# A change to a kernel

A Trainium2 kernel in raw Bass. Each change is traced through the code before it is run; then its result is given, and at the end why.

## The inputs

From the reference program:

~~~python
D_MODEL = 1024
BATCH = 1
SEQ = 256
DEPTH = 2
GRID_W = 64
CTX_LEN = 256
D_MIX = 1024
HEAD_DIM = 64
EPS = 1e-6
A_GROUPS = 4
A_WIDTH = A_GROUPS * HEAD_DIM
CHUNK = 128
B_HEADS = 8
B_KV_HEADS = 2
B_GROUP = B_HEADS // B_KV_HEADS
B_WIDTH = B_HEADS * HEAD_DIM
B_KV_WIDTH = B_KV_HEADS * HEAD_DIM
Q_BLOCK = 128
ATTN_SCALE = HEAD_DIM ** -0.5
ROPE_THETA = 10000.0
HALF_ROT = HEAD_DIM // 2
ROPE_FREQS = HALF_ROT // 2
C_HEADS = 4
C_WIDTH = C_HEADS * HEAD_DIM
M_CHUNK = 128
F_BIAS_LO = 3.0
F_BIAS_HI = 6.0
SPLIT_SIZES = (A_WIDTH, A_WIDTH, A_WIDTH,
               B_WIDTH, B_KV_WIDTH, B_KV_WIDTH, B_WIDTH,
               C_WIDTH, C_WIDTH, C_WIDTH, C_WIDTH, C_WIDTH, 4 * C_HEADS)
D_IN = 3 * A_WIDTH + 2 * B_WIDTH + 2 * B_KV_WIDTH + 5 * C_WIDTH + 4 * C_HEADS
N_MIXERS = 2
N_A_LAYERS = (DEPTH + 1) // 2
N_B_LAYERS = DEPTH // 2
ATTN_SCALE_2 = HEAD_DIM ** -0.5
A_DILATED = ((128, 1), (512, 4), (2048, 16))
A_N_GROUPS = 3
B_HEADS_2 = D_MODEL // HEAD_DIM
def setup_inputs(seed=0):
    out = dict(first_inputs(seed))
    for name, value in second_inputs(seed + 1).items():
        if name != "x":
            out[name + "_2"] = value
    return out
def setup_inputs(seed=0):
    import zlib
    import numpy as np
    out = dict(_drawn_inputs(seed))
    spreads = {}
    factors = {'b_ada': 4.506,
     'g_norm': 5.502,
     'b_s': 8.0,
     'g_q': 8.0,
     'g_k': 8.0,
     'g_head': 8.0,
     'norm_mix_2': 8.0,
     'norm_ffn_2': 4.813,
     'rel_bias_2': 4.696,
     'a_q_norm_2': 8.0,
     'a_k_norm_2': 8.0,
     'b_f_bias_2': 8.0,
     'b_q_norm_2': 8.0,
     'b_k_norm_2': 8.0,
     'router_group_b_2': 7.751,
     'router_expert_b_2': 8.0}
    for name, (base, spread) in spreads.items():
        noise = np.random.default_rng([zlib.crc32(name.encode()), seed]).standard_normal(out[name].shape)
        drawn = base * np.exp(spread * noise) if base else spread * noise
        out[name] = __import__('jax').numpy.asarray(drawn.astype(out[name].dtype))
    for name, factor in factors.items():
        out[name] = (out[name] * factor).astype(out[name].dtype)
    return out
~~~

## The kernel

This version passes the check below. Parts that the changes do not touch are left out, as marked.

~~~python
from contextlib import ExitStack
import numpy as np
import concourse.bass as bass
from concourse import mybir
F32 = mybir.dt.float32
F32R = mybir.dt.float32r
ALU = mybir.AluOpType
ACT = mybir.ActivationFunctionType
AX = mybir.AxisListType
D = 1024
KB = D // 128
T = 4
# ... lines 13 to 19 left out
D_IN = 3344
AU, AV, AZ, BQ, BK, BV, BZ, CQ, CK, CV, CO, CZ, CG = 0, 256, 512, 768, 1280, 1408, 1536, 2048, 2304, 2560, 2816, 3072, 3328
RING = 6
SLOT = 2048
GELU = 0.7978845608028654
N_EXP = 16
CONV = 3
FF = 256
PLACES = ((0,), (0, 1), (1,), (1,))
EXPERTS = [(s, e) for e in range(4) for s in (1, 0, 2, 3)]
MOE_UNITS = [(x, t) for x, (s, _) in enumerate(EXPERTS) for t in PLACES[s]]
MOE_ITEMS = [(0, 0), (0, 1)] + [it for x in range(1, N_EXP) for it in ((x, 0), (x, 1), (x - 1, 2))] + [(N_EXP - 1, 2)]
R_HOT, R_G16, R_LOGITS = 72, 192, 256
CHUNKS = [(3072, 3344), (1024, 1536), (512, 1024), (0, 512), (2048, 2560), (2560, 3072), (1536, 2048)]
CTX_LAST = [(3328, 3344), (1280, 1536), None, None, (2304, 2560), (2560, 2816), None]
VC, VCC, VC2, VG, VNM, VNF, VBS = 0, 8, 16, 24, 40, 56, 72
NVA = 80
K_ID, K_J, K_U, K_L, K_MU, K_ML, K_ONE, K_COS, K_SIN, K_W4, K_EPS, K_D1, K_D2, K_D3, K_H, K_SIDES, K_SUM = \
    0, 128, 256, 384, 512, 640, 768, 896, 1024, 1152, 1156, 1157, 1165, 1168, 1192, 1208, 1210
NK = 1230
# ... lines 40 to 46 stand in the diff
def max_steps(group):
    t0, blocks, _ = group
    return [(t, a) for t in range(2) for a in range(2)] if blocks == 4 else [(None, a) for a in range(2)]
def ring_items():
    items = []
    def chunk(kind, layer, lo, hi):
        for half in range(2):
            items.append((kind, layer, lo, hi, half))
# ... lines 55 to 57 left out
    for n in range(len(CHUNKS)):
        if n + 1 < len(CHUNKS):
            items.append(("win", 0, *CHUNKS[n + 1], 0))
        for kind, layer, c in MODS_BEHIND[0].get(n, ()):
            chunk(kind, layer, c * 512, c * 512 + 512)
        if n + 1 < len(CHUNKS):
            items.append(("win", 0, *CHUNKS[n + 1], 1))
    for c in MODS_DURING[0]:
# ... lines 66 to 75 stand in the diff
        chunk("wout", 1, n * 512, n * 512 + 512)
    for half in range(2):
# ... lines 78 to 94 left out
def build(nc, A, out):
    es = ExitStack()
    with es:
        def sb(name, cols, rows=128):
# ... lines 99 to 104 left out
        XT = sb("XT", KB * 512).rearrange("p (k n) -> p k n", k=KB)
        p_at = nc.sbuf_base
# ... lines 107 to 116 left out
        def split(name, cols, at):
            return nc.alloc_sbuf_tensor_at(name, [128, cols], F32R, offset=at)[:, :]
# ... lines 119 to 127 left out
        K = sb("K", NK)
        VA, VB, VD = sb("VA", NVA), sb("VB", 48), sb("VD", 96)
        vrows = Qf[:, 4000:4384]
        silu_c = sb("silu_c", 40)
        M1 = sb("M1", 96).rearrange("p (l s j) -> p l s j", l=2, s=2)
        M2 = sb("M2", 96).rearrange("p (l j) -> p l j", l=2)
        A1 = sb("A1", 32).rearrange("p (l s j) -> p l s j", l=2, s=2)
# ... lines 135 to 157 left out
        WH = split("WH", 4 * 512, gr_at).rearrange("p (c n) -> p c n", c=4)
        WL = split("WL", RING * SLOT, ring_at).rearrange("p (c n) -> p c n", c=RING)
        XH = split("XH", KB * 512, q_at).rearrange("p (k n) -> p k n", k=KB)
        XL = split("XL", KB * 512, xt_at).rearrange("p (k n) -> p k n", k=KB)
        YP = split("YP", 2 * KB * 256, xt_at).rearrange("p (s k n) -> p s k n", s=2, k=KB)
        ps = es.enter_context(nc.psum_tensor("ps", [128, 4096], F32))[:, :]
        hankel = nc.dram_tensor("hankel", [2, 3, 48, HANKEL], F32).ap()
        def bank(b, lo=0, hi=512):
            return ps[:, b * 512 + lo:b * 512 + hi]
# ... lines 167 to 184 left out
        gtmp = sm(64)
# ... lines 186 to 192 left out
        def S(name):
            if name not in sem:
                sem[name] = es.enter_context(nc.semaphore(name))
            return sem[name]
# ... lines 197 to 199 left out
        items = ring_items()
        for name in ("const_in", "rows_in", "rows_late", "x_in", "oh_in", "chain_dve", "chain_act", "pe_freed", "dve_freed",
                     "vec_T", "vec_cols", "silu_e", "silu_done", "ada_sums", "ada_cols", "mods_done",
                     "sq_sum", "xs", "xs_T", "xt_act", "xt_dve", "proj", "evict", "a2d", "d2a", "p2d", "d2p",
                     "p2a", "a2p", "row_scores", "row_max", "row_sum", "row_log", "max_rows", "max_T", "shift_rows", "scores", "probs",
# ... lines 205 to 211 stand in the diff
        class Count:
            def __init__(self):
                self.n = {}
            def up(self, name, k=1):
                self.n[name] = self.n.get(name, 0) + k
                return self.n[name]
# ... lines 218 to 220 left out
        for it in items:
            flat += [it + item for item in MOE_ITEMS] if it[0] == "moe" else [it]
        index = {}
        for n, it in enumerate(flat):
            index[it] = n
        def slot(n):
            return ring[:, (n % RING) * SLOT:(n % RING + 1) * SLOT]
        def item_ready(eng, n):
            eng.wait_ge(full[n % RING], 16 * fills[n])
        fills, per_slot = [], [0] * RING
        for n, it in enumerate(flat):
            per_slot[n % RING] += 2 if it[0] == "moe" and it[3] < 2 else 1
            fills.append(per_slot[n % RING])
        def dma_item(sp, n):
            it = flat[n]
            s = full[n % RING]
            if it[0] == "bwf":
                src = A["b_w_in_2"][0, :, 3072:3088].rearrange("(k p) n -> p k n", p=128)
# ... lines 239 to 254 stand in the diff
            if kind == "ada2":
                dve_items += 1
                released.append(("dve_freed", dve_items))
                continue
# ... lines 259 to 268 stand in the diff
                    units_at[n] = units
# ... lines 270 to 279 left out
                tiles = T if kind == "wout" and it[1] == 0 else 2
                released.append(("outp", outs + tiles - 1 if it[2] == 0 else outs))
                continue
            else:
                released.append(("w_lo", 48 * it[1] + MOE_ITEMS.index(it[2:4]) + 1))
                continue
            released.append(("proj", units))
# ... lines 287 to 295 stand in the diff
            return acc[:, a % 2, a // 2 % 2, :]
        def ada_cols_at(a):
            return bank(7 - a % 2 if a < 4 else 7, 8 * a, 8 * a + 8)
# ... lines 299 to 311 left out
        def _(sp):
            def free(n):
                for s_, value in used(n):
                    sp.wait_ge(s_, value)
# ... lines 316 to 340 left out
            sp.dma_start(K, A["consts"]).then_inc(S("const_in"), 16)
            while n < len(flat):
# ... lines 343 to 352 left out
                _, layer, x, part = flat[n]
                s, e = EXPERTS[x]
                free(n - RING)
                if (x, part) == (0, 0):
                    sp.wait_ge(S("groups"), layer + 1)
# ... lines 358 to 399 left out
        def block_weights(kind, l, chunks, k, n):
            lo = chunks[n][1]
# ... lines 402 to 415 stand in the diff
        SHIFT1 = [split(f"SHIFT1_{n}", 512, p_at + 4 * (2 * n * D_IN + AV)) for n in range(2)]
# ... lines 417 to 436 left out
        def pool_block2(pool):
# ... lines 438 to 448 left out
            nc.gpsimd.tensor_copy(jrev, K[:, K_J:K_J + 128]).then_inc(S("rounded"), 1)
# ... lines 450 to 462 left out
            nc.gpsimd.tensor_copy(rounded[:, 128:384], K[:, K_MU:K_MU + 256]).then_inc(S("rounded"), 1)
            nc.gpsimd.tensor_copy(both, K[:, K_H:K_H + 16]).then_inc(S("rounded"), 1)
        def act_block2(act, c, link, norm, transposed_rows, evict, from_dve, rstd_small, exponentials, row_sums, row_logs, gate_rows_out, s_):
            def split_x(n, half):
                act.wait_ge(S("xt_act"), 4 * n + 2 * half - 2)
                act.wait_ge(S("xt_dve"), 4 * n + 2 * half - 2)
# ... lines 469 to 647 left out
                        ops = ada_ops("ada2", 1, mod[n // 3])
# ... lines 649 to 832 left out
                ops = (op for ch in chunks for op in ada_ops("ada2", 1, ch))
# ... lines 834 to 1226 left out
        def rows(ap, n):
            return ap.unsqueeze(1).to_broadcast([ap.shape[0], n] + list(ap.shape[1:]))
# ... lines 1229 to 1245 left out
        def _(pool):
            nc.gpsimd.memset(RELB[32:33, :], NEG).then_inc(S("chain_pool"), 1)
            pool.dma_start(RELB[0:32, :], A["rel_bias_2"]).then_inc(S("rel_in"), 16)
# ... lines 1249 to 1253 left out
                           Qf[0:48, 0:6 * HANKEL].rearrange("c (g j) -> c g j", g=6)).then_inc(S("hk_out"), 16)
            pool.wait_ge(S("hk_out"), 16)
# ... lines 1256 to 1266 stand in the diff
            high(0)
            for q in range(56):
# ... lines 1269 to 1275 stand in the diff
                for half, w in enumerate((CQ, CV)):
                    pool.wait_ge(S("bz_tanh"), 2 * l + half + 1)
                    e, x = P[:, tiles, w:w + 256], P[:, tiles, BZ + 256 * half:BZ + 256 * half + 256]
                    nc.gpsimd.tensor_scalar(e, e, 0.5, 0.5, ALU.mult, ALU.add).then_inc(S("chain_pool"), 1)
                    chained += 1
                    pool.wait_ge(S("chain_pool"), chained)
                    nc.gpsimd.tensor_tensor(x, x, e, ALU.mult).then_inc(S("bz_silu"), 1)
# ... lines 1283 to 1290 left out
        def _(act):
# ... lines 1292 to 1315 left out
            act.dma_start(Pf[0:33, 5000:5000 + 3 * HANKEL], A["bucket_onehot"]).then_inc(S("oh_in"), 16)
# ... lines 1317 to 1321 left out
            s_.activation(silu_c[:, 0:24], VA[:, 0:24], ACT.Tanh, scale=0.5).then_inc(S("silu_e"), 1)
            def roots_ready():
                link(s_.activation(warm, eps, ACT.Sqrt))
            def first_rows():
                for t in range(T):
                    act.wait_ge(S(f"x_in_{t}"), 16)
                    link(s_.activation(XS[:, t, :], X[:, t, :], ACT.Square, accum_out=ss[:, t:t + 1]))
                s_.activation(rstd, ss, ACT.Sqrt, scale=1.0 / D, bias=eps).then_inc(S("a2d"), 1)
                from_dve()
                for t in range(T):
                    s_.activation(XS[:, t, :], X[:, t, :], ACT.Identity, scale=rstd[:, t:t + 1]
                                  ).then_inc(S("xs"), 1)
            def normalized_rows(tiles):
                roots_ready()
                for t in tiles:
                    act.wait_ge(S("x_tile"), c.up("x_tile"))
                    link(s_.activation(XS[:, t, :], X[:, t, :], ACT.Square, accum_out=ss[:, t:t + 1]))
                    s_.activation(rstd[:, t:t + 1], ss[:, t:t + 1], ACT.Sqrt, scale=1.0 / D, bias=eps
                                  ).then_inc(S("a2d"), 1)
                    from_dve()
                    s_.activation(XS[:, t, :], X[:, t, :], ACT.Identity, scale=rstd[:, t:t + 1]
                                  ).then_inc(S("xs"), 1)
            def twice_normalized_rows():
                roots_ready()
                for t in LAT:
# ... lines 1347 to 1357 left out
                    s_.activation(XS[:, t, :], y, ACT.Identity, scale=rstd[:, t:t + 1]).then_inc(S("xs"), 1)
            def norm(tiles, scale, shift, mods=0, dst=None):
                normalized_rows(tiles)
                if mods:
                    act.wait_ge(S("mods_done"), mods)
                transposed_rows(tiles, scale, shift, dst)
# ... lines 1364 to 1366 left out
            def transposed_block(k, tiles, scale, shift, dst=None):
                act.wait_ge(S("xs_T"), c.up("xs_T", 2) - 1)
                for s in ((0, 1) if len(tiles) == 4 else (0,)):
                    lo, hi = (256, 512) if s == 0 else (0, 256)
# ... lines 1371 to 1382 stand in the diff
                high(0)
                high(1)
                for k in (2, 4, 6):
                    if k + 2 < KB:
                        transposed_block(k + 2, range(T), scale, shift)
                    high(k)
                    high(k + 1)
            def evict(dst, src):
                u = c.up("evict") - 1
                act.wait_ge(S("proj"), u + 1)
                s_.activation(dst, src(bank(u % 4)), ACT.Copy).then_inc(S("evict"), 1)
            def from_dve():
                act.wait_ge(S("d2a"), c.up("d2a"))
            def tanh(dst, src, scale=0.5):
                s_.activation(dst, src, ACT.Tanh, scale=scale).then_inc(S("a2d"), 1)
            def rstd_small(dst, src, n):
                from_dve()
                s_.activation(dst, src, ACT.Sqrt, scale=1.0 / n, bias=eps).then_inc(S("a2d"), 1)
# ... lines 1401 to 1442 left out
            def attention_block1(l, logs):
                steps = row_steps(l)
                units = sum(blocks for _, blocks, _ in GROUPS[l])
# ... lines 1446 to 1457 left out
                for u in range(units):
# ... lines 1459 to 1464 left out
                    for q, h in logs[each * u:each * u + each]:
                        z = ZM[:, q, 128 * h:128 * h + 128]
                        s_.activation(z, z, ACT.Exp, bias=NMT[:, 4 * q + h:4 * q + h + 1]).then_inc(S("zm_exp"), 1)
            def block1(l):
# ... lines 1469 to 1483 stand in the diff
                    evict(QT[:, a, L[0] * 128:512], lambda b: b[:, L[0] * 128:512])
# ... lines 1485 to 1489 left out
                act.wait_ge(S("evict"), c.at("evict"))
                for half, w in enumerate((CQ, CV)):
                    s_.activation(P[:, L[0]:T, w:w + 256], P[:, L[0]:T, BZ + 256 * half:BZ + 256 * half + 256],
                                  ACT.Tanh, scale=0.5).then_inc(S("bz_tanh"), 1)
                attention_block1(l, [(q, h) for q in range(8) if q % 4 >= 2 or l == 0 for h in range(4)])
                for n in range(len(mlstm_units(l))):
# ... lines 1496 to 1498 left out
                    s_.activation(E[:, n % 2, 0:512], bank(4 + n % 2), ACT.Copy).then_inc(S("z_T_sb"), 1)
                if l == 1:
                    act.dma_start(GF, b128(A["g_final"])).then_inc(S("gf_in"), 16)
# ... lines 1502 to 1515 left out
        def _(dve):
# ... lines 1517 to 1521 left out
            def to(name, ins):
                ins.then_inc(S(name), 1)
                dve.wait_ge(S(name), c.up(name))
            def tt(out_, a, b, op):
                return v.tensor_tensor(out_, a, b, op)
# ... lines 1527 to 1546 left out
            def ada_ops(kind, l, ch):
                b_ = c.up("ada_dve") % 2
                sides = ((0, 0), (1, 8)) if kind == "ada" else ((0, 16),)
# ... lines 1550 to 1566 left out
            def ada(kind, l, ch):
                for _ in ada_ops(kind, l, ch):
                    pass
                ada_cols()
                a = c.up("ada") - 1
                pending.append((kind, l, ch, a, bank(6 + a % 2, 0, 8)))
            def ada_cols():
                if pending:
                    kind, l, ch, a, b = pending.pop()
                    dve.wait_ge(S("ada_cols"), a + 1)
                    src = b.rearrange("p (s j) -> p s j", s=2)
                    if kind == "ada":
                        link(tt(M1[:, l, :, 4 * ch:4 * ch + 4], src,
                                rows(VB[:, l * 24 + 4 * ch:l * 24 + 4 * ch + 4], 2), ALU.add))
# ... lines 1581 to 1595 stand in the diff
                if kind == "ada":
                    for s in range(2):
                        ins = v.scalar_tensor_tensor(A1[:, l, s, :], M1[:, l, s, 8:16], 1.0,
                                                     VA[:, VG + 8 * l:VG + 8 * l + 8], ALU.add, ALU.mult)
                        if s == 0:
                            link(ins)
                else:
                    for s, (at, col) in enumerate(((VNM, 8), (VNF, 32))):
                        ins = v.scalar_tensor_tensor(A2[:, l, s, :], M2[:, l, col:col + 8], 1.0,
                                                     VA[:, at + 8 * l:at + 8 * l + 8], ALU.add, ALU.mult)
                        if s == 0:
                            link(ins)
                to("mods_done", ins)
# ... lines 1609 to 1612 left out
            def norm(tiles, scale, shift, dst=None):
                for k in range(1, KB, 2):
                    transposed_block(k, tiles, scale, shift, dst)
            def transposed_block(k, tiles, scale, shift, dst=None):
                dve.wait_ge(S("xs_T"), c.up("xs_T", 2))
                for s in ((0, 1) if len(tiles) == 4 else (0,)):
                    lo, hi = (256, 512) if s == 0 else (0, 256)
# ... lines 1620 to 1628 stand in the diff
                low(0)
                low(1)
                for k in (2, 4, 6):
                    if k + 2 < KB:
                        transposed_block(k + 3, range(T), scale, shift)
                    low(k)
                    low(k + 1)
# ... lines 1636 to 1756 left out
                ops = (op for ch in chunks for op in ada_ops("ada2", 0, ch))
# ... lines 1758 to 1826 left out
            def twice_inverted(t):
# ... lines 1828 to 1836 left out
                link(v.reciprocal(rstd[:, t - 2:t - 1], rstd[:, t - 2:t - 1]))
# ... lines 1838 to 1862 stand in the diff
                        link(ts(GQK[:, :, 0:64], GQK[:, :, 0:64], 0.125))
# ... lines 1864 to 1869 stand in the diff
                link(v.tensor_copy(BB, bank(7, 0, 64)))
                to("d2p", tt(Z, LI, BB[:, 0:32], ALU.subtract))
                from_pe()
                to("d2p", v.tensor_copy(Ef[:, 0:512], bank(4)))
# ... lines 1874 to 1913 left out
                dve.wait_ge(S("zm_exp"), 32 + 16 * l)
                dve.wait_ge(S("bz_silu"), 2 * l + 2)
# ... lines 1916 to 1961 left out
            def mlstm(l):
                units = mlstm_units(l)
# ... lines 1964 to 1995 left out
                for n in range(len(units) + 2):
# ... lines 1997 to 2000 left out
                    if n >= 2:
# ... lines 2002 to 2008 stand in the diff
                link(v.tensor_copy(hi.bitcast(F32R), bank(g, 0, HANKEL)[0:48, :]))
                ins = tt(lo.bitcast(F32R), bank(g, 0, HANKEL)[0:48, :], hi, ALU.subtract)
                if g < 2:
                    link(ins)
# ... lines 2013 to 2021 stand in the diff
            dve_block2(dve, c, invert_rstd, link, to, tt, ts, from_act, from_pe, ada_ops, ada_cols, pending, mods, norm, row_max, split_max, columns_of, out_proj, v)
        @block.tensor
        def _(pe):
# ... lines 2025 to 2035 left out
            def ada(sides, to=None):
                a, n = c.up("ada") - 1, c.up("ada_dve")
                pe.wait_ge(S("dve_freed"), 2 * n)
                to = bank(6 + a % 2, 0, 8) if to is None else to
                for s in range(sides):
                    for j in range(4):
# ... lines 2042 to 2051 stand in the diff
                        ins = mm(ada_rows_at(a)[32 * k:32 * k + 32, :], silu_c[:, 4 * half + k:4 * half + k + 32], w[:, k, :],
                                 start=(half == 0), stop=(half == 1))
                    ins.then_inc(S("ada_used"), 1)
            def ada_row_cols(chunks):
# ... lines 2056 to 2067 stand in the diff
                    for t in tiles:
                        if k == 0:
                            pe.wait_ge(S("xs"), c.up("xs"))
                        ins = tp(bank(k, 128 * t, 128 * t + 128), XS[:, t, 128 * k:128 * k + 128])
                    ins.then_inc(S("xs_T"), 1)
                if k == KB - 1:
                    c.up("xt_act", 4)
                    c.up("xt_dve", 4)
                    pe.wait_ge(S("xt_act"), 2)
                    pe.wait_ge(S("xt_dve"), 2)
            def norm_by_tile(tiles):
# ... lines 2079 to 2092 left out
                pe.wait_ge(S("xt_act"), c.up("xt_act", 4))
                pe.wait_ge(S("xt_dve"), c.up("xt_dve", 4))
            def unit(fill):
                u = c.up("proj") - 1
                if u >= 4:
                    pe.wait_ge(S("evict"), u - 3)
                fill(bank(u % 4)).then_inc(S("proj"), 1)
            def project(b, t, its, lo, hi, width, kk=4, lhs=lambda kb, t: XT[:, kb, 128 * t:128 * t + 128], blocks=range(KB)):
                for half, n in enumerate(its):
                    item_ready(pe, n)
                    w = slot(n)[:, 0:kk * width].rearrange("p (k n) -> p k n", k=kk)
                    for k in range(kk):
                        if half * kk + k not in blocks:
                            continue
# ... lines 2107 to 2128 stand in the diff
                        ins.then_inc(S("win_used"), 1)
            def from_dve(n=1):
                pe.wait_ge(S("d2p"), c.up("d2p", n))
# ... lines 2132 to 2146 left out
            def attention_block1(l):
                groups, chunks = GROUPS[l], MODS_DURING[l]
                units = [(g, kb) for g, (_, blocks, _) in enumerate(groups) for kb in range(blocks)]
                steps = row_steps(l)
                def step(n):
                    g, t, a = steps[n]
                    t0, blocks, kv = groups[g]
# ... lines 2154 to 2160 left out
                def transposed_scores(u):
                    g, kb = units[u]
                    t0, _, kv = groups[g]
# ... lines 2164 to 2170 left out
                def values(u):
                    g, kb = units[u]
                    _, blocks, kv = groups[g]
# ... lines 2174 to 2228 left out
            def mlstm(l):
                units, done = mlstm_units(l), 8 * l
# ... lines 2231 to 2234 left out
                def queries_by_keys(n):
                    cols, _, _, _, _ = tile_and_rows(n)
# ... lines 2237 to 2243 left out
                def transposed(n):
                    cols, _, q, d, j = tile_and_rows(n)
# ... lines 2246 to 2258 left out
                def numerators(n):
                    _, t, _, _, _ = tile_and_rows(n)
# ... lines 2261 to 2282 left out
            def block1(l):
                L = list(range(T)) if l == 0 else list(LAT)
                n = len(L)
                pe.wait_ge(S("mods_done"), l + 1)
                if l == 0:
                    norm(range(T), range(6, KB))
# ... lines 2289 to 2310 stand in the diff
                mm(bank(7, 32, 64), ones, LF, start=True, stop=True).then_inc(S("p2d"), 1)
# ... lines 2312 to 2340 left out
                pe.wait_ge(S("evict"), c.at("proj"))
# ... lines 2342 to 2344 left out
                pe.wait_ge(S("bz_silu"), 2 * l + 2)
# ... lines 2346 to 2352 left out
                def y_blocks(kbs):
                    from_dve()
                    for kb in kbs:
                        unit(lambda b: [tp(b[:, 128 * t:128 * t + 128], P[:, t, YB[kb]:YB[kb] + 128]) for t in L][-1])
                y_blocks((0, 1))
# ... lines 2358 to 2378 stand in the diff
            pe_block2(pe, c, mm, tp, ada, norm_by_tile, unit, project, from_dve, head, max_rows_transposed, row_bank, gate_rows, out_proj, gate_sets)
# ... lines 2380 to 2392 left out
        for half, at in ((0, s // 64), (1, s % 64)):
# ... lines 2394 to 2426 left out
def kernel(**inputs):
# ... lines 2428 to 2432 left out
    A = {n: nc.dram_tensor("in_" + n, a.shape, F32, kind="ExternalInput").ap() for n, a in arrays.items()}
# ... lines 2434 to 2437 left out
~~~

## The check

Each version is built for the chip and then run in the instruction-level simulator with its race detector on. The run must end, and the outputs must be finite and agree with the reference within bounds. A version can fail by a data race, a semaphore race, a deadlock, NaN or inf, wrong values, a read of memory that it has not written, or a refusal by the build. The simulator fills memory that was never written with NaN and refuses most reads of bytes that still belong to an earlier tile.

## Change 1, to the kernel above

~~~diff
--- before.py
+++ after.py
@@ -40,7 +40,7 @@
 HANKEL = 384
 DILATION = ((128, 1), (512, 4), (2048, 16))
 MODS_BEHIND = ({0: (('ada', 0, 4), ('ada', 0, 5)), 1: (('ada', 1, 0),), 2: (('ada', 1, 1), ('ada', 1, 2)), 3: (('ada', 1, 3),), 4: (('ada', 1, 4), ('ada', 1, 5))},
-               {0: (('ada2', 0, 3),), 1: (('ada2', 0, 4),), 2: (('ada2', 0, 5),), 3: (('ada2', 0, 6),), 4: (('ada2', 0, 7),), 5: (('ada2', 0, 8),), 6: (('ada2', 0, 9),)})
+               {0: (('ada3', 0, 3),), 1: (('ada3', 0, 4), ('ada3', 0, 5)), 2: (('ada3', 0, 6),), 3: (('ada3', 0, 7), ('ada3', 0, 8)), 4: (('ada3', 0, 9),)})
 MODS_DURING = ((0, 1, 2), (10, 11))
 GROUPS = ([(2, 4, 0), (2, 4, 1), (0, 2, 0), (0, 2, 1)], [(2, 4, 0), (2, 4, 1)])
 UNITS_BLOCK1 = 20
@@ -66,10 +66,14 @@
         chunk("ada2", 0, c * 512, c * 512 + 512)
     for n in range(2):
         chunk("wout", 0, n * 512, n * 512 + 512)
-    for n, (lo, hi) in enumerate(CHUNKS):
-        chunk("win", 1, lo, hi)
+    chunk("win", 1, *CHUNKS[0])
+    for n in range(len(CHUNKS)):
+        if n + 1 < len(CHUNKS):
+            items.append(("win", 1, *CHUNKS[n + 1], 0))
         for kind, layer, c in MODS_BEHIND[1].get(n, ()):
             chunk(kind, layer, c * 512, c * 512 + 512)
+        if n + 1 < len(CHUNKS):
+            items.append(("win", 1, *CHUNKS[n + 1], 1))
     for c in MODS_DURING[1]:
         chunk("ada2", 0, c * 512, c * 512 + 512)
     for n in range(2):
@@ -205,7 +209,7 @@
                      "pv", "o_used", "ones_in", "rounded", "gate_rows", "gate_rows_sb", "yT", "yT_act", "yT_dve", "outp", "hk_ps", "hk_sb", "hk_out", "hk_in",
                      "moe_gu", "moe_exp", "moe_hid", "moe_T", "moe_hT", "w_hi", "w_lo", "w_used", "h_lo", "x_hi", "x_lo",
                      "out_done", "chain_pool", "gf_in", "rel_in", "moe_dve", "vec_in", "ada_used", "ada_rows_sb", "ada_sums_done", "ada_cols0", "x_in_0", "x_in_1", "x_in_2", "x_in_3",
-                     "bz_tanh", "bz_silu", "zm_exp", "b_hi", "b_lo", "b_used", "y_hi", "y_lo", "gains", "xt_hi", "xt_lo", "win_lo", "win_used",
+                     "bz_tanh", "bz_silu", "zm_exp", "b_hi", "b_lo", "b_used", "y_hi", "y_lo", "gains", "xt_hi", "xt_lo", "win_hi", "win_lo", "win_lo1", "win_used",
                      "groups", "perm_T", "perm_T_sb", "px", "px_act", "px_dve", "lf_abs", "lf_ln", "lf", "cums", "cums_sb", "x_tile", "gained", "moe_y", "yg", "y_rows", "logits_T", "logits_sb",
                      "args_exp", "vw", "kv", "states", "qk", "z", "z_T", "z_T_sb", "from_state", "inter", "num", "num_used"):
             S(name)
@@ -239,16 +243,16 @@
                 dst = slot(n)[:, 0:KB * 16].rearrange("p (k n) -> p k n", k=KB)
             else:
                 kind, layer, lo, hi, half = it
-                w = A[{"ada": "w_ada", "ada2": "w_ada_2", "win": "w_in", "wout": "w_out", "awin": "a_w_in_2",
+                w = A[{"ada": "w_ada", "ada2": "w_ada_2", "ada3": "w_ada_2", "win": "w_in", "wout": "w_out", "awin": "a_w_in_2",
                        "awout": "a_w_out_2", "bwin": "b_w_in_2", "bwout": "b_w_out_2"}[kind]]
                 src = w[layer, half * 512:half * 512 + 512, lo:hi].rearrange("(k p) n -> p k n", p=128)
                 dst = slot(n)[:, 0:4 * (hi - lo)].rearrange("p (k n) -> p k n", k=4)
             sp.dma_start(dst, src).then_inc(s, 16)
         released, units, outs, dve_items, ada_items, mixed = [], 0, 0, 0, 0, 0
-        units_at = {}
+        units_at, chunk_units = {}, {}
         for n, it in enumerate(flat):
             kind = it[0]
-            if kind == "ada":
+            if kind in ("ada", "ada3"):
                 ada_items += 1
                 released.append(("ada_used", ada_items))
                 continue
@@ -259,10 +263,11 @@
             first = len(it) < 5 or it[4] == 0
             if kind == "win":
                 if first:
-                    units += T if it[1] == 0 or CTX_LAST[CHUNKS.index(it[2:4])] else 2
-                    if it[1] == 0:
-                        released.append(("win_used", 7 * CHUNKS.index(it[2:4]) + 4))
-                        continue
+                    ch = CHUNKS.index(it[2:4])
+                    units += T if it[1] == 0 or CTX_LAST[ch] else 2
+                    chunk_units[it[1], ch] = units
+                    released.append(("win_used", 49 * it[1] + 7 * ch + 4))
+                    continue
             elif kind in ("awin", "bwin"):
                 if first:
                     units += 2
@@ -287,9 +292,9 @@
         def used(n):
             r = released[n]
             return [(S(name), value) for name, value in (r if isinstance(r, list) else [r])]
-        ADA_ORDER = [(0, ch) for ch in range(4)] + [it[1:] for n in range(7) for it in MODS_BEHIND[0].get(n, ())]
-        def ada_index(l, ch):
-            return ADA_ORDER.index((l, ch))
+        ADA_ORDER = [("ada", 0, ch) for ch in range(4)] + [it for l in range(2) for n in range(7) for it in MODS_BEHIND[l].get(n, ())]
+        def ada_index(kind, l, ch):
+            return ADA_ORDER.index((kind, l, ch))
         def ada_rows_at(a):
             return bank(3 + a % 3) if a < 4 else bank(4 + a % 3)
         def ada_copy_at(a):
@@ -402,14 +407,19 @@
             it = index[(kind, l, lo, lo + 512, k // 4)]
             return slot(it)[:, 512 * (k % 4):512 * (k % 4) + 512], it
         rounded = split("rounded", 400, p_at + 4 * 12672)
-        def win_block(q):
+        PR = split("PR", 2 * D_IN, p_at)
+        HIGH2 = [WH[:, n] for n in range(4)] + [PR[:, D_IN * t + at:D_IN * t + at + 512] for t in range(2) for at in (AU, AZ, BZ, CO)]
+        HIGHS = ([WH[:, n] for n in range(4)], HIGH2)
+        def win_block(l, q):
             lo, hi = CHUNKS[q // 8]
             w, k = hi - lo, q % 8
-            it = index[("win", 0, lo, hi, k // 4)]
+            it = index[("win", l, lo, hi, k // 4)]
             cols = slice((k % 4) * w, (k % 4) * w + w)
-            return it, slot(it)[:, cols], WH[:, q % 4, 0:w], WL[:, it % RING, cols]
-        def win_block_used(q):
-            return ("win_used", 7 * (q // 8) + q % 8 + 1) if q % 8 < 7 else ("proj", T * (q // 8 + 1))
+            return it, slot(it)[:, cols], HIGHS[l][q % len(HIGHS[l])][:, 0:w], WL[:, it % RING, cols]
+        def win_block_used(l, q):
+            return ("win_used", 49 * l + 7 * (q // 8) + q % 8 + 1) if q % 8 < 7 else ("proj", chunk_units[l, q // 8])
+        def half_chunk(k, half):
+            return range(8 * k + 4 * half, 8 * k + 4 * half + 4) if k < len(CHUNKS) else ()
         jrev = rounded[:, 0:128]
         ident_r, causal, both = rounded[:, 0:128], [rounded[:, 128:256], rounded[:, 256:384]], rounded[:, 384:400]
         PB = [Ef[:, 0:1024], PTf[:, 0:1024]]
@@ -1256,11 +1266,11 @@
             chained = 1
             def high(q):
                 nonlocal chained
-                it, w, hi, _ = win_block(q)
+                it, w, hi, _ = win_block(0, q)
                 if q % 4 == 0:
                     item_ready(pool, it)
                 if q >= 4:
-                    name, value = win_block_used(q - 4)
+                    name, value = win_block_used(0, q - 4)
                     pool.wait_ge(S(name), value)
                 nc.gpsimd.tensor_copy(hi, w).then_inc(S("chain_pool"), 1)
                 chained += 1
@@ -1269,7 +1279,7 @@
                 if q < 55:
                     high(q + 1)
                 pool.wait_ge(S("chain_pool"), chained - (q < 55))
-                _, w, hi, lo = win_block(q)
+                _, w, hi, lo = win_block(0, q)
                 nc.gpsimd.tensor_tensor(lo, w, hi.bitcast(F32), ALU.subtract).then_inc(S("win_lo"), 1)
             for l in range(2):
                 tiles = slice(0, T) if l == 0 else slice(2, T)
@@ -1371,12 +1381,15 @@
                     ins = s_.activation(XT[:, k, lo:hi] if dst is None else dst[:, k, :], bank(k, lo, hi), ACT.Identity,
                                         scale=scale(s)[:, k:k + 1], bias=shift(s)[:, k:k + 1])
                 ins.then_inc(S("xt_act"), 1)
-            def first_layer_rows(scale, shift):
+            def split_rows(l, scale, shift):
                 def high(k):
-                    act.wait_ge(S("xt_act" if k % 2 == 0 else "xt_dve"), k // 2 + 1)
+                    act.wait_ge(S("xt_act" if k % 2 == 0 else "xt_dve"), 4 * l + k // 2 + 1)
                     s_.activation(XH[:, k], XT[:, k], ACT.Copy).then_inc(S("xt_hi"), 1)
-                first_rows()
-                act.wait_ge(S("mods_done"), 1)
+                if l == 0:
+                    first_rows()
+                else:
+                    normalized_rows(range(T))
+                act.wait_ge(S("mods_done"), l + 1)
                 transposed_block(0, range(T), scale, shift)
                 transposed_block(2, range(T), scale, shift)
                 act.wait_ge(S("hk_out"), 16)
@@ -1469,15 +1482,24 @@
                 L = list(range(T)) if l == 0 else list(LAT)
                 if l == 0:
                     act.wait_ge(S("const_in"), 16)
-                if l == 0:
-                    first_layer_rows(lambda s: A1[:, 0, s, :], lambda s: M1[:, 0, s, 0:8])
-                else:
-                    norm(range(T), lambda s: A1[:, l, s, :], lambda s: M1[:, l, s, 0:8], mods=l + 1)
+                split_rows(l, lambda s: A1[:, l, s, :], lambda s: M1[:, l, s, 0:8])
+                def highs(blocks):
+                    for q in blocks if l == 1 else ():
+                        it, w, hi_, _ = win_block(1, q)
+                        if q % 4 == 0:
+                            item_ready(act, it)
+                        if q >= len(HIGH2):
+                            name, value = win_block_used(1, q - len(HIGH2))
+                            act.wait_ge(S(name), value)
+                        s_.activation(hi_, w, ACT.Copy).then_inc(S("win_hi"), 1)
+                highs(range(12))
                 for k, (lo, hi) in enumerate(CHUNKS):
+                    highs(half_chunk(k + 1, 1))
                     for t in range(T):
                         rng = (lo, hi) if (t >= 2 or l == 0) else CTX_LAST[k]
                         if rng:
                             evict(P[:, t, rng[0]:rng[1]], lambda b, r=rng: b[:, 0:r[1] - r[0]])
+                    highs(half_chunk(k + 2, 0))
                     if k < 6:
                         post(l, k, L)
                 for a in range(4):
@@ -1581,15 +1603,19 @@
                     else:
                         link(tt(M2[:, l, 4 * ch:4 * ch + 4], src[:, 0, :],
                                 VD[:, l * 48 + 4 * ch:l * 48 + 4 * ch + 4], ALU.add))
-            def ada_copy(l, ch):
-                a = ada_index(l, ch)
+            def ada_copy(kind, l, ch):
+                a = ada_index(kind, l, ch)
                 dve.wait_ge(S("ada_used"), 2 * a + 2)
                 to("ada_rows_sb", v.tensor_copy(ada_copy_at(a), ada_rows_at(a)))
             def ada_sums(flushes, chunks):
                 dve.wait_ge(S("ada_cols0"), flushes)
-                for l, ch in chunks:
-                    ins = tt(M1[:, l, :, 4 * ch:4 * ch + 4], ada_cols_at(ada_index(l, ch)).rearrange("p (s j) -> p s j", s=2),
-                             rows(VB[:, l * 24 + 4 * ch:l * 24 + 4 * ch + 4], 2), ALU.add)
+                for kind, l, ch in chunks:
+                    b = ada_cols_at(ada_index(kind, l, ch))
+                    if kind == "ada":
+                        ins = tt(M1[:, l, :, 4 * ch:4 * ch + 4], b.rearrange("p (s j) -> p s j", s=2),
+                                 rows(VB[:, l * 24 + 4 * ch:l * 24 + 4 * ch + 4], 2), ALU.add)
+                    else:
+                        ins = tt(M2[:, l, 4 * ch:4 * ch + 4], b[:, 0:4], VD[:, l * 48 + 4 * ch:l * 48 + 4 * ch + 4], ALU.add)
                 to("ada_sums_done", ins)
             def mods(kind, l):
                 ada_cols()
@@ -1620,9 +1646,9 @@
                     ins = v.tensor_scalar(XT[:, k, lo:hi] if dst is None else dst[:, k, :], bank(k, lo, hi), scale(s)[:, k:k + 1],
                                           shift(s)[:, k:k + 1], ALU.mult, ALU.add)
                 ins.then_inc(S("xt_dve"), 1)
-            def first_layer_rows(scale, shift):
+            def split_rows(l, scale, shift):
                 def low(k):
-                    dve.wait_ge(S("xt_hi"), k + 1)
+                    dve.wait_ge(S("xt_hi"), 8 * l + k + 1)
                     tt(XL[:, k], XT[:, k], XH[:, k].bitcast(F32), ALU.subtract).then_inc(S("xt_lo"), 1)
                 transposed_block(1, range(T), scale, shift)
                 transposed_block(3, range(T), scale, shift)
@@ -1838,25 +1864,25 @@
                 link(ts(X[:, t, :], y, rstd[:, t - 2:t - 1]))
             def block1(l):
                 L = list(range(T)) if l == 0 else list(LAT)
-                if l == 0:
-                    first_layer_rows(lambda s: A1[:, 0, s, :], lambda s: M1[:, 0, s, 0:8])
-                else:
-                    norm(range(T), lambda s: A1[:, l, s, :], lambda s: M1[:, l, s, 0:8])
+                split_rows(l, lambda s: A1[:, l, s, :], lambda s: M1[:, l, s, 0:8])
+                def lows(blocks):
+                    for q in blocks if l == 1 else ():
+                        dve.wait_ge(S("win_hi"), q + 1)
+                        _, w, hi_, lo_ = win_block(1, q)
+                        tt(lo_, w, hi_.bitcast(F32), ALU.subtract).then_inc(S("win_lo1"), 1)
+                lows(range(12))
                 for k, (lo, hi) in enumerate(CHUNKS):
-                    for kind, layer, ch in MODS_BEHIND[l].get(k, ()) if l == 1 else ():
-                        ada(kind, layer, ch)
+                    lows(half_chunk(k + 1, 1))
                     units = 4 if (l == 0 or CTX_LAST[k]) else 2
-                    if k == 6 and l == 1:
-                        ada_cols()
-                        to("d2p", v.memset(gtmp[:, 0:1], 0.0))
-                    before = [[it[1:] for it in MODS_BEHIND[0].get(k - n, ())] if l == 0 else [] for n in (1, 2)]
+                    before = [MODS_BEHIND[l].get(k - n, ()) for n in (1, 2)]
                     for it in before[0]:
                         ada_copy(*it)
                     dve.wait_ge(S("evict"), c.up("evict", units))
                     if before[1]:
-                        ada_sums(3 + k, before[1])
-                    if k == 6 and l == 0:
-                        mods("ada", 1)
+                        ada_sums(5 * l + 3 + k, before[1])
+                    if k == 6:
+                        if l == 0:
+                            mods("ada", 1)
                         to("d2p", v.memset(gtmp[:, 0:1], 0.0))
                     if l == 0 and k == 0:
                         dve.wait_ge(S("rows_in"), 16 * ROWS_EARLY)
@@ -1864,6 +1890,7 @@
                     if l == 0 and k == 5:
                         dve.wait_ge(S("rows_late"), 16 * ROWS_LATE)
                         to("gains", ts(G2[:, 0:4:2], G2[:, 0:4:2], 0.125))
+                    lows(half_chunk(k + 2, 0))
                     if k < 6:
                         post(l, k, L)
                 from_pe()
@@ -2002,7 +2029,7 @@
                         normalized(n - 2)
                     if n == 6 and l == 0:
                         head_sums(l, (0, 1))
-            ada_copy(0, 0)
+            ada_copy("ada", 0, 0)
             for g in range(3):
                 dve.wait_ge(S("hk_ps"), g + 1)
                 hi, lo = (Qf[0:48, (3 * a + g) * HANKEL:(3 * a + g + 1) * HANKEL] for a in range(2))
@@ -2013,9 +2040,9 @@
             to("hk_sb", ins)
             invert_rstd(range(T))
             for ch in range(1, 4):
-                ada_copy(0, ch)
-                ada_sums(ch, [(0, ch - 1)])
-            ada_sums(4, [(0, 3)])
+                ada_copy("ada", 0, ch)
+                ada_sums(ch, [("ada", 0, ch - 1)])
+            ada_sums(4, [("ada", 0, 3)])
             mods("ada", 0)
             block1(0)
             block1(1)
@@ -2042,10 +2069,10 @@
                         ins = mm(to[:, 4 * s + j:4 * s + j + 1], acc[:, n % 2, s, 128 * j:128 * j + 128],
                                  ones[:, 0:1], start=True, stop=True)
                 ins.then_inc(S("ada_cols"), 1)
-            def ada_rows(l, ch):
-                a = ada_index(l, ch)
+            def ada_rows(kind, l, ch):
+                a = ada_index(kind, l, ch)
                 for half in range(2):
-                    n = index[("ada", l, 512 * ch, 512 * ch + 512, half)]
+                    n = index[(kind, l, 512 * ch, 512 * ch + 512, half)]
                     item_ready(pe, n)
                     w = slot(n).rearrange("p (k n) -> p k n", k=4)
                     for k in range(4):
@@ -2056,12 +2083,14 @@
                 flushes = c.up("flushes") - 1
                 if flushes > 4:
                     pe.wait_ge(S("ada_sums_done"), flushes)
-                for l, ch in chunks:
-                    a = ada_index(l, ch)
+                for kind, l, ch in chunks:
+                    a = ada_index(kind, l, ch)
                     pe.wait_ge(S("ada_rows_sb"), a + 1)
+                    to, sides = (slice(0, 5, 4), K[:, K_SIDES:K_SIDES + 2]) if kind == "ada" else \
+                        (slice(0, 1), K[:, K_SUM + 16:K_SUM + 17])
                     for j in range(4):
-                        ins = mm(ada_cols_at(a)[:, j:j + 5:4], ada_copy_at(a)[:, 128 * j:128 * j + 128],
-                                 K[:, K_SIDES:K_SIDES + 2], start=True, stop=True)
+                        ins = mm(ada_cols_at(a)[:, j + to.start:j + to.stop:to.step or 1], ada_copy_at(a)[:, 128 * j:128 * j + 128],
+                                 sides, start=True, stop=True)
                 ins.then_inc(S("ada_cols0"), 1)
             def norm(tiles, blocks=range(KB)):
                 for k in blocks:
@@ -2107,22 +2136,23 @@
                         ins = mm(b[:, 0:hi - lo], lhs(half * kk + k, t), w[:, k, lo:hi],
                                  start=(half == 0 and k == 0), stop=(half == len(its) - 1 and k == kk - 1))
                 return ins
-            def project_split(n):
-                w = CHUNKS[n][1] - CHUNKS[n][0]
-                us = [c.up("proj") - 1 for _ in range(T)]
+            def project_split(l, n):
+                lo, hi = CHUNKS[n]
+                parts = [(t, (lo, hi) if l == 0 or t >= 2 else CTX_LAST[n]) for t in range(T)]
+                parts = [(t, slice(r[0] - lo, r[1] - lo), c.up("proj") - 1) for t, r in parts if r]
                 for k in range(KB):
                     q = 8 * n + k
-                    _, _, hi, lo = win_block(q)
+                    _, _, high, low = win_block(l, q)
                     if n == 0:
-                        pe.wait_ge(S("xt_lo"), k + 1)
-                    pe.wait_ge(S("win_lo"), q + 1)
-                    for t in range(T):
-                        if k == 0 and us[t] >= 4:
-                            pe.wait_ge(S("evict"), us[t] - 3)
-                        b, cols = bank(us[t] % 4, 0, w), slice(128 * t, 128 * t + 128)
-                        mm(b, XH[:, k, cols], hi, start=(k == 0), stop=False)
-                        mm(b, XH[:, k, cols], lo, start=False, stop=False)
-                        ins = mm(b, XL[:, k, cols], hi, start=False, stop=(k == KB - 1))
+                        pe.wait_ge(S("xt_lo"), 8 * l + k + 1)
+                    pe.wait_ge(S("win_lo" if l == 0 else "win_lo1"), q + 1)
+                    for t, r, u in parts:
+                        if k == 0 and u >= 4:
+                            pe.wait_ge(S("evict"), u - 3)
+                        b, cols = bank(u % 4, 0, r.stop - r.start), slice(128 * t, 128 * t + 128)
+                        mm(b, XH[:, k, cols], high[:, r], start=(k == 0), stop=False)
+                        mm(b, XH[:, k, cols], low[:, r], start=False, stop=False)
+                        ins = mm(b, XL[:, k, cols], high[:, r], start=False, stop=(k == KB - 1))
                         if k == KB - 1:
                             ins.then_inc(S("proj"), 1)
                     if k < KB - 1:
@@ -2289,22 +2319,11 @@
                 else:
                     norm_by_tile(range(T))
                 for k, (lo, hi) in enumerate(CHUNKS):
-                    its = [index[("win", l, lo, hi, h)] for h in range(2)]
-                    if l == 0:
-                        project_split(k)
-                    for t in range(T) if l == 1 else ():
-                        r = (lo, hi) if (l == 0 or t >= 2) else CTX_LAST[k]
-                        if r:
-                            unit(lambda b: project(b, t, its, r[0] - lo, r[1] - lo, hi - lo))
-                    if l == 0:
-                        if k > 1:
-                            ada_row_cols([it[1:] for it in MODS_BEHIND[0][k - 2]])
-                        for it in MODS_BEHIND[0].get(k, ()):
-                            ada_rows(*it[1:])
-                    if l == 1 and k > 0:
-                        ada(1)
-                    if l == 1 and k == 6:
-                        ada(1)
+                    project_split(l, k)
+                    if k > 1 and k - 2 in MODS_BEHIND[l]:
+                        ada_row_cols(MODS_BEHIND[l][k - 2])
+                    for it in MODS_BEHIND[l].get(k, ()):
+                        ada_rows(*it)
                 from_dve()
                 for d in range(2):
                     mm(bank(7, 16 * d, 16 * d + 16), tri[d], LF[:, 16 * d:16 * d + 16], start=True, stop=True)
@@ -2358,21 +2377,21 @@
                 out_proj("wout", l, L, lambda kb, t: P[:, t, BQ + 128 * (kb - 2):BQ + 128 * (kb - 1)] if 2 <= kb < 6
                          else XT[:, kb, 128 * t:128 * t + 128], lambda: y_blocks((6, 7)))
             pe.wait_ge(S("silu_done"), 1)
-            ada_rows(0, 0)
-            ada_rows(0, 1)
+            ada_rows("ada", 0, 0)
+            ada_rows("ada", 0, 1)
             pe.wait_ge(S("oh_in"), 16)
             pe.wait_ge(S("rel_in"), 16)
             pe.wait_ge(S("chain_pool"), 1)
             for g in range(3):
                 mm(bank(g, 0, HANKEL)[0:48, :], RELB[0:33, :], Pf[0:33, 5000 + g * HANKEL:5000 + (g + 1) * HANKEL],
                    start=True, stop=True).then_inc(S("hk_ps"), 1)
-            ada_row_cols([(0, 0)])
+            ada_row_cols([("ada", 0, 0)])
             for ch in (2, 3):
-                ada_rows(0, ch)
-                ada_row_cols([(0, ch - 1)])
+                ada_rows("ada", 0, ch)
+                ada_row_cols([("ada", 0, ch - 1)])
             pe.wait_ge(S("hk_sb"), 1)
             norm(range(T), range(3))
-            ada_row_cols([(0, 3)])
+            ada_row_cols([("ada", 0, 3)])
             norm(range(T), range(3, 6))
             block1(0)
             block1(1)
~~~

### Trace

1. Hunks in order.
- `MODS_BEHIND[1]` becomes seven `ada3` chunks behind k=0..4.
- `ring_items` interleaves layer 1 `win` halves with them.
- New semaphores are `win_hi` and `win_lo1`.
- `dma_item` maps `ada3` to `w_ada_2`. The release list sends `ada3` to `ada_used`, and layer 1 `win` first halves to `win_used` 49+7ch+4.
- `ADA_ORDER` gains kinds and layer 1.
- `PR`/`HIGH2` place 12 high buffers in WH and P tiles 0,1.
- Pool passes l=0. ACT and DVE get `split_rows(l)`, `highs` and `lows`.
- `ada_sums` writes M2 for `ada3`, and PE's `ada_row_cols` uses a `K_SUM+16` selector.
- `project_split(l, n)` handles context column ranges. PE's `ada(1)` and DVE's `ada` calls and `ada_cols()` flush leave the layer 1 loop.

2. Do the high buffers meet live data in P? They cover columns 0:512, 512:1024, 1536:2048 and 2816:3328 of tiles 0 and 1. Layer 1 evicts context tiles only to 3328:3344, 1280:1536, 2304:2560 and 2560:2816, all disjoint. The last buffer ends at 3344+3328=6672, below 6688. Layer 0's readers of P are behind `act.wait_ge(S("x_tile"), ...)` in `normalized_rows`, which follows the layer 0 output projection. `bz_tanh` in layer 1 touches `L[0]:T`, tiles 2 and 3 only. `SHIFT1[0]` overlaps tile 0 at 256:768; its uses are left out.

3. Split of x in layer 1. ACT `high(k)` waits `4*l + k//2 + 1`: k=0 gives `xt_act` 5, k=7 gives `xt_dve` 8, each with four increments per layer. DVE `low(k)` waits `xt_hi` 8+k+1, and PE waits `xt_lo` 8+k+1. Each counter gains eight per layer. `norm_by_tile` ends with `xt_act`/`xt_dve` at 8, so PSUM banks are free before projection.

4. `win_used`: PE adds 7 per chunk, 49 in layer 0. Layer 1 chunk 0 block 3 gives 53 = 49+4, matching the release. Block 7 goes to `proj` with `chunk_units[1, ch]`, the same running `units` that the old release used. CTX_LAST gives 4,4,2,2,4,4,2 units, and `parts` builds the same numbers.

5. High buffer reuse. q=12 waits `win_block_used(1, 0)` = 50, and q=19 waits block 7, `proj` of chunk 0. The index q%12 matches the distance of 12. PE reads `high` and `low` after `win_lo1` q+1, DVE writes that after `win_hi` q+1, and ACT after `item_ready`. The slot release comes from PE, so it is behind all three.

6. Can the ring deadlock? Items from the layer start: 0,1 chunk 0; 2 w1h0; 3,4 ada3; 5 w1h1; 6 w2h0; 7-10 ada3; 11 w2h1; 12 w3h0; 13,14; 15 w3h1; 16 w4h0; 17-20; 21 w4h1; 22 w5h0; 23,24; 25; 26; 27.
- ACT's first 12 blocks need items 0,1,2 only.
- At k=1 ACT asks for item 11 before evicting chunk 1. Item 11 needs item 5, freed at `proj` of chunk 1. PE can finish it: its four banks were evicted at k=0, and DVE's lows 12..15 need only `win_hi` 16.
- At k=1 after eviction, item 12 needs item 6, `win_used` 67. Chunk 2 blocks 0..3 have lows 16..19, and its banks are evicted.
- At k=3, item 21 needs items 12..15. Item 15 is freed by `proj` of chunk 3, whose banks were evicted before.
- At k=4, item 25 needs 17..19, which `ada_rows` at k=3 frees. Before them `ada_row_cols` waits copies 13,14, made by DVE at k=2.
- At k=5, item 27 needs 21, chunk 4's `proj`. No cycle appears.

7. Flush counts. PE flushes are 4 initial, 5 in layer 0 (k=2..6), then 10..14. DVE waits `5*l+3+k`: k=2 gives 10, k=6 gives 14. PE's flush 10 waits `ada_sums_done` 9, which DVE reached as 3+1+5. `ada_used` for a=12 is 26, since 12 earlier chunks gave 24.

8. Ada banks in layer 1: a=12 in bank 4, 13 in 5, 14 in 6, 15 in 4, 16 in 5, 17 in 6, 18 in 4. Bank 4 is rewritten by 15 after flush k=2 waited `ada_rows_sb` 13, and by 18 after flush k=4 waited 16. Bank 5 is rewritten after copies 13 and 14. The accumulator copy slot repeats every four: copy 16 follows flush 10, which read copy 12. DVE reading bank 4 beside PE writing bank 5 is no collision, since the Trainium skill counts collisions per bank and quadrant.

9. Are the `ada3` values right? The stationary operand is `silu_c[:, 4*half+k:...+32]`, so row 32k+16 carries the third conditioning vector (column 16 onward), as `ada2` uses side offset 16. The selector `K_SUM+16` is column 1226, inside NK=1230. Its contents are not printed; a width of 20 fits a row-modulo-32 selector over 16 experts plus 4 groups. The output `[:, j:j+1]` is one column, and DVE reads `b[:, 0:4]`. Chunks 3..9 plus 0..2 and 10,11 fill M2 layer 0.

10. Removed waits. Seven PE `ada(1)` and seven DVE `ada` calls go together, so `ada` and `ada_dve` stay balanced. Parity changes: layer 1's later chunks use a=3,4 (banks 7,6) where they had 10,11 (banks 6,7). Layer 0's a=1,2 already use both banks under the same attention code. Was something pending when the flush went? A pending result in bank 6 or 7 would already have been overwritten by the layer 1 transposes, so none was left. Block 2's use of the new parity is in left-out lines.

11. Hand-over at k=6: DVE sums flush 14, then gives `d2p`. PE waits it before bank 7's `mm`. One `d2p` memset per layer meets one `from_dve()`.

12. Legality: ACT and DVE write F32R in SBUF as `XH` and `XL` already do. Moving slices of 16, 256 and 512 columns stay in one bank. Accumulation starts at k=0 in a separate bank per unit.

13. Weighing: the riskiest new access is ACT writing highs into P tiles 0,1. Against layer 0's readers it is closed by the `x_tile` wait, and on reuse by `win_block_used(1, q - len(HIGH2))`. Ring order and flush counts close by count. What remains open is unseen: the contents of `K_SUM`, uses of `gr_at` and `SHIFT1`, and block 2's bank parity. The forecast is that the version passes.

Verdict before the run: it passes the check (chance of passing: 77 in 100).

### Result

The version passed the check.

## Why change 1 passed

A near version failed with a data race:

~~~text
PsumBankConflict: PSUM bank conflict (core 0): DVE READ(ps) and the earlier PE WRITE(ps) both use PSUM bank 7, partitions 0-31, and nothing orders them: the earlier instruction is PE instruction #1960 and engine DVE is only synchronized with PE instructions through #1957.
Prior Instruction I-9437 :  PE Matmult out=[dt.float32@ps_set+3616:[[4096, 128], [1, 32]]] in=[dt.float32@small_set+88:[[1000, 128], [1, 32]], dt.float32@K_set+768:[[1230, 128], [1, 128]]] start_tensor_calc=True stop_tensor_calc=True tile_size=(128, 128) tile_position=(0, 0)  update:S[p2d]++1
[cut]
~~~

From that version to this one:

~~~diff
--- before.py
+++ after.py
@@ -1875,6 +1875,4 @@
                     lows(half_chunk(k + 1, 1))
                     units = 4 if (l == 0 or CTX_LAST[k]) else 2
-                    if k == 6 and l == 1:
-                        to("d2p", v.memset(gtmp[:, 0:1], 0.0))
                     before = [MODS_BEHIND[l].get(k - n, ()) for n in (1, 2)]
                     for it in before[0]:
@@ -1883,6 +1881,7 @@
                     if before[1]:
                         ada_sums(5 * l + 3 + k, before[1])
-                    if k == 6 and l == 0:
-                        mods("ada", 1)
+                    if k == 6:
+                        if l == 0:
+                            mods("ada", 1)
                         to("d2p", v.memset(gtmp[:, 0:1], 0.0))
                     if l == 0 and k == 0:
~~~

The easiest place to break is the hand-over of bank 7 at k = 6 in layer 1. Every `ada3` sum is read there, since `ada_cols_at` gives bank 7 for a ≥ 4. The last flush is number 14, for a = 18, columns 144 to 147. PE then writes the gate sums into columns 0 to 63 of the same bank. PE's wait on `ada_sums_done` covers only the previous flush, so `from_dve()` on `d2p` is the only printed order between the last DVE read and those writes.

In this version `ada_sums(5 * l + 3 + k, before[1])` runs first, and `to("d2p", v.memset(...))` follows it under `if k == 6:`. The near version signalled `d2p` for layer 1 before the sums.

Its message names PE instruction #1960, a write at ps+3616. That is 7·512+32, the printed `mm(bank(7, 32, 64), ones, LF, ...)`. DVE was synchronized through #1957, likely the flush's last matmul, with the three gate matmuls after it. The DVE read is likely the one in `ada_sums`; the message does not print it. The columns differ, but the Trainium skill's PSUM page makes the conflict one of bank and quadrant, so disjoint columns do not help.

The trace in hindsight. The forecast was right. Step 11 decided it: "DVE sums flush 14, then gives `d2p`", with the counts of step 7 behind it. Step 13 did not rank this hand-over as the riskiest access, although the near version failed exactly there.

Step 12 is false in "Moving slices of 16, 256 and 512 columns": chunk 0 is (3072, 3344), so latent tiles use 272 columns as well, which also fit one bank.

Step 2 (`SHIFT1`), step 9 (contents of `K_SUM`) and step 10 (block 2's bank parity, and that no result was pending) rested on left-out lines or inference. The pass settles them for the simulator's check. Nothing was run on a chip.

To carry over. When results read by one engine move to a PSUM bank that another engine writes next, check that the hand-over signal comes after the last read of that bank, even if the columns are disjoint.
